# A change to a kernel

A Trainium2 kernel in raw Bass. Each change is traced through the code before it is run; then its result is given, and at the end why.

## The inputs

From the reference program:

~~~python
D_MODEL = 1024
BATCH = 1
SEQ = 256
DEPTH = 2
N_META = 16
A_HEADS = 8
A_HEAD_DIM = 64
KV_LATENT = 128
IDX_HEADS = 8
IDX_DIM = 64
TOPK_MAX = 256
Q_BLOCK = 128
R_HEADS = 4
R_QK_DIM = 64
R_V_DIM = 128
R_CHUNK = 128
ROPE_BASE = 10000.0
N_EXPERTS = 64
N_GROUPS = 8
TOP_GROUPS = 4
TOP_K = 8
D_EXPERT = 256
D_SHARED = 256
ROUTE_SCALE = 2.5
MOE_BLOCK = 128
DN_ALPHA = (2 * DEPTH) ** 0.25
DN_BETA = (8 * DEPTH) ** -0.25
EPS = 1e-6
IN_COLS = (A_HEADS * A_HEAD_DIM, KV_LATENT, IDX_HEADS * IDX_DIM, IDX_DIM, IDX_HEADS,
           R_HEADS * R_QK_DIM, R_HEADS * R_QK_DIM, R_HEADS * R_V_DIM, R_HEADS * R_V_DIM)
D_IN = sum(IN_COLS)
SPLIT_POINTS = tuple(int(v) for v in np.cumsum(IN_COLS)[:-1])
V_COL_START = SPLIT_POINTS[6]
V_COL_END = SPLIT_POINTS[7]
MIX_WIDTH = A_HEADS * A_HEAD_DIM + R_HEADS * R_V_DIM
kernel_name = "hymba_dsa_retnet_deepnorm_moe"
_drawn_inputs = setup_inputs
def setup_inputs(seed: int = 0) -> dict:
    key = jax.random.key(seed)
    ks = jax.random.split(key, 24)
    L = DEPTH
    def nrm(k, shape, scale):
        return jax.random.normal(k, shape, jnp.float32) * scale
    x = nrm(ks[0], (BATCH, SEQ, D_MODEL), 1.0)
    meta_tokens = nrm(ks[1], (N_META, D_MODEL), 1.0)
    w_in = nrm(ks[2], (L, D_MODEL, D_IN), D_MODEL ** -0.5)
    w_in = w_in.at[:, :, V_COL_START:V_COL_END].multiply(DN_BETA)
    w_uk = nrm(ks[3], (L, A_HEADS, A_HEAD_DIM, KV_LATENT), KV_LATENT ** -0.5)
    w_uv = nrm(ks[4], (L, A_HEADS, KV_LATENT, A_HEAD_DIM), KV_LATENT ** -0.5 * DN_BETA)
    kv_norm_w = 1.0 + nrm(ks[5], (L, KV_LATENT), 0.02)
    ret_norm_w = 1.0 + nrm(ks[6], (L, R_HEADS * R_V_DIM), 0.02)
    w_o = nrm(ks[7], (L, MIX_WIDTH, D_MODEL), MIX_WIDTH ** -0.5 * DN_BETA)
    ln1_g = 1.0 + nrm(ks[8], (L, D_MODEL), 0.02)
    ln1_b = nrm(ks[9], (L, D_MODEL), 0.02)
    w_router = nrm(ks[10], (L, D_MODEL, N_EXPERTS), D_MODEL ** -0.5)
    router_bias = nrm(ks[11], (L, N_EXPERTS), 0.01)
    w_gate = nrm(ks[12], (L, N_EXPERTS, D_MODEL, D_EXPERT), D_MODEL ** -0.5)
    w_up = nrm(ks[13], (L, N_EXPERTS, D_MODEL, D_EXPERT), D_MODEL ** -0.5)
    w_down = nrm(ks[14], (L, N_EXPERTS, D_EXPERT, D_MODEL), D_EXPERT ** -0.5 * DN_BETA)
    ws_gate = nrm(ks[15], (L, D_MODEL, D_SHARED), D_MODEL ** -0.5)
    ws_up = nrm(ks[16], (L, D_MODEL, D_SHARED), D_MODEL ** -0.5)
    ws_down = nrm(ks[17], (L, D_SHARED, D_MODEL), D_SHARED ** -0.5 * DN_BETA)
    ln2_g = 1.0 + nrm(ks[18], (L, D_MODEL), 0.02)
    ln2_b = nrm(ks[19], (L, D_MODEL), 0.02)
    return {"x": x, "meta_tokens": meta_tokens, "w_in": w_in, "w_uk": w_uk, "w_uv": w_uv,
            "kv_norm_w": kv_norm_w, "ret_norm_w": ret_norm_w, "w_o": w_o,
            "ln1_g": ln1_g, "ln1_b": ln1_b, "w_router": w_router, "router_bias": router_bias,
            "w_gate": w_gate, "w_up": w_up, "w_down": w_down,
            "ws_gate": ws_gate, "ws_up": ws_up, "ws_down": ws_down,
            "ln2_g": ln2_g, "ln2_b": ln2_b}
def setup_inputs(seed=0):
    import zlib
    import numpy as np
    out = dict(_drawn_inputs(seed))
    spreads = {}
    factors = {'kv_norm_w': 8.0, 'ret_norm_w': 3.068}
    for name, (base, spread) in spreads.items():
        noise = np.random.default_rng([zlib.crc32(name.encode()), seed]).standard_normal(out[name].shape)
        drawn = base * np.exp(spread * noise) if base else spread * noise
        out[name] = __import__('jax').numpy.asarray(drawn.astype(out[name].dtype))
    for name, factor in factors.items():
        out[name] = (out[name] * factor).astype(out[name].dtype)
    return out
~~~

## The kernel

This version passes the check below. Parts that the changes do not touch are left out, as marked.

~~~python
from contextlib import ExitStack
import numpy as np
import concourse.bass as bass
from concourse import mybir
F32 = mybir.dt.float32
I32 = mybir.dt.int32
ALU = mybir.AluOpType
ACT = mybir.ActivationFunctionType
AX = mybir.AxisListType.X
D = 1024
SEQ = 256
DEPTH = 2
META = 16
T = META + SEQ
A_HEADS, A_DIM, LAT = 8, 64, 128
I_HEADS = 8
N_SEL = min(256, SEQ // 4)
R_HEADS, R_QK, R_V = 4, 64, 128
# ... lines 19 to 23 left out
KC = D // 128
CHUNKS = [(0, 16), (16, 128), (144, 128)]
KEYS = [16, 144, 272]
# ... lines 27 to 29 left out
PAIRS = E // 2
# ... lines 31 to 46 left out
IN_COLS = [(1736, 2248), None, (640, 1152), (0, 512), (1224, 1736), (2248, 2760)]
# ... lines 48 to 50 left out
FIRST = [0, META]
def tally(rows):
    at, tables = 0, []
# ... lines 54 to 62 left out
PROJ_ORDER = [["v1", "v2", "v0", "ki", "ckv", "qi0", "qi1", "qi2", "qi3", "qa0", "qa1", "qa2", "qa3",
               "qk1", "qk2", "qk0"] + with_meta(l, ["g1", "g2"], "g0") for l in range(DEPTH)]
ON_DVE = ("ki", "qi1", "qi3")
PROJ = tally(PROJ_ORDER)
PROJ_ACT = tally([[n for n in row if n not in ON_DVE] for row in PROJ_ORDER])
# ... lines 68 to 76 stand in the diff
              (0, 0): {0: (6,), 1: (4, 5), 2: (2, 3)}, (1, 0): {1: (4, 5), 2: (2, 3)}}
TURNED = dict(zip(EVENTS, tally([[(n, half) for n in TURN_ORDER[e] for half in range(1 if n == 0 else 2)] for e in EVENTS])))
FEATURE_ACT = dict(zip(EVENTS, tally([[n for n in TURN_ORDER[e] if n for _ in range(1 if e == "start" else 4)]
# ... lines 80 to 91 left out
SUM_BANKS = [(4,), (0, 1), (2, 3)]
EXTRA_SUMS = [EXTRA * len(row) for row in SUM_ORDER]
SCORED = [3, 5]
SHARED = tally([[1, 2] + ([0] if l == 0 else []) for l in range(DEPTH)])
RET_ORDER = [[1, 2, 0], [1, 2]]
RET = tally(RET_ORDER)
# ... lines 98 to 104 stand in the diff
        [(2, h) for h in range(8)] + [(1, h) for h in range(8)]]
JOB_BASE = [0, 17]
# ... lines 107 to 112 stand in the diff
TENTH_AT = 384
def shape_constants():
    p = np.arange(128)
    c = {"ident": np.eye(128), "ones": np.ones((128, 128)), "alpha": ALPHA * np.eye(128)}
# ... lines 117 to 119 left out
    for n, (t0, w) in enumerate(CHUNKS):
# ... lines 121 to 136 left out
def decoder_kernel(nc, a, out):
    ctx = ExitStack()
    with ctx:
        def sb(name, shape, dt=F32):
            return ctx.enter_context(nc.sbuf_tensor(name, shape, dt))
        def sem(name):
            return ctx.enter_context(nc.semaphore(name))
        def per_layer(name):
            return [sem(f"{name}_{l}") for l in range(DEPTH)]
        bank = [ctx.enter_context(nc.psum_tensor(f"bank{i}", [128, 512], F32)) for i in range(8)]
# ... lines 147 to 153 left out
        ROWS_AT, FEATURES_AT, REGION_AT, REGION = 0, 3 * D, 3 * D + KC * T, 15232
        SMALL_AT = REGION_AT + REGION
# ... lines 156 to 158 left out
        region = arena[:, REGION_AT:SMALL_AT]
        ln_par = sb("ln_par", [128, 2, D])
        const = sb("const", [128, N_CONST])
        wuk, wuv, wr, retn_w = [arena[:, SMALL_AT + j * 512:SMALL_AT + (j + 1) * 512] for j in range(4)]
        wuk = wuk.rearrange("p (j c) -> p j c", j=4)
        wuv = wuv.rearrange("p (h d) -> p h d", h=8)
# ... lines 165 to 176 left out
        neg_max = sb("neg_max", [128, 17])
        row_sum = sb("row_sum", [128, 17])
        row_inv = sb("row_inv", [128, 17])
# ... lines 180 to 187 left out
        mx = carve([("qa", 4 * T), ("qi", 4 * T), ("kw", T), ("kd", T), ("ckvF", T), ("spare", 1360), ("ckv", 3 * 128),
                    ("ckvT", T), ("wi", 24), ("rot", 3 * 512), ("logit", 4 * T), ("v", 3 * 512), ("gate", 3 * 512),
                    ("rl", 2 * T), ("qk", 4 * T), ("lat", 8 * T), ("mask", 416), ("work", T)])
        qaT = mx["qa"].rearrange("p (b t) -> p b t", t=T)
        qiT = mx["qi"].rearrange("p (b t) -> p b t", t=T)
        kwT, kdT, ckvF = mx["kw"], mx["kd"], mx["ckvF"]
        ckv = mx["ckv"].rearrange("p (c f) -> p c f", c=3)
        ckvT = mx["ckvT"]
        wi = mx["wi"].rearrange("p (c h) -> p c h", c=3)
        rot = mx["rot"].rearrange("p (c f) -> p c f", c=3)
        rot_a, rot_b = mx["qk"][:, 0:512], mx["qk"][:, 512:1024]
        v_tok = mx["v"].rearrange("p (c f) -> p c f", c=3)
        gate = mx["gate"].rearrange("p (c f) -> p c f", c=3)
# ... lines 201 to 215 stand in the diff
                    ("gates", 192), ("logitT", T), ("score", 192),
                    ("biased", 192), ("best2", 192), ("grp", 24),
                    ("gt", 192), ("eq", 192), ("rank", 24), ("picked", 192), ("chosen", 192), ("tmp", 192),
                    ("gsum", 3), ("ginv", 3), ("cmax", 1), ("hid0", 256), ("quads", 256)])
        mo.update({name: region[:, at:at + n] for name, at, n in
# ... lines 221 to 251 left out
        k, at = {}, 0
# ... lines 253 to 269 left out
        small_mix = sem("small_mix")
# ... lines 271 to 273 left out
        ln_par_in = sem("ln_par_in")
        ln_cols_in = sem("ln_cols_in")
# ... lines 276 to 283 stand in the diff
        ckv_rstd_ready = sem("ckv_rstd_ready")
# ... lines 285 to 289 left out
        q0_ready = sem("q0_ready")
        index_done = sem("index_done")
        index_relu = sem("index_relu")
# ... lines 293 to 310 left out
        logits_done = sem("logits_done")
        logits_masked = sem("logits_masked")
        max_ready = sem("max_ready")
        exp_done = sem("exp_done")
        inv_ready = sem("inv_ready")
        prob_ready = sem("prob_ready")
        prob_turned = sem("prob_turned")
# ... lines 318 to 326 stand in the diff
        ln_var_ready = sem("ln_var_ready")
# ... lines 328 to 396 left out
        def meta_quads(b, cols, rows=META):
# ... lines 398 to 400 left out
        def _(sp):
            def load_in(l, s, k0=0, k1=KC, arrived=None):
                src = w_in_v[l:l + 1, :, k0:k1, IN_COLS[s][0]:IN_COLS[s][1]].rearrange("l p k n -> (l p) k n")
                sp.dma_start(in_slot(s)[:, k0:k1, :], src).then_inc(arrived or w_in_in[s], 16)
            def load_key(l):
                for c0, c1, at in KEY_PARTS:
                    src = w_in_v[l:l + 1, :, :, c0:c1].rearrange("l p k n -> (l p) k n")
                    sp.dma_start(in_slot(KEY)[:, :, at:at + c1 - c0], src).then_inc(w_in_in[KEY], 16)
            def load_out(l, n):
                src = w_o_v[l:l + 1, :, 4 * n:4 * n + 4, :].rearrange("l p k n -> (l p) k n")
                sp.dma_start(ring[:, 1 + n, :].rearrange("p (k n) -> p k n", k=4), src).then_inc(w_in_in[1 + n], 16)
            def load_part(l, p, at, part, freed=None, user=None):
# ... lines 413 to 416 left out
                src = (gate_v, up_v, down_v)[part][bass.ds(l * PAIRS + p, 1)].rearrange("o p e n -> (o p) e n")
                if s == TENTH:
                    for e in range(2):
                        sp.dma_start(slot(s)[e], src[:, e, :]).then_inc(slot_in[s], 16)
                else:
                    sp.dma_start(slot(s), src).then_inc(slot_in[s], 16)
            def load_tenth_half(l, e):
                src = gate_v[bass.ds(l * PAIRS + 3, 1)].rearrange("o p e n -> (o p) e n")
                sp.dma_start(slot(TENTH)[e], src[:, e, :]).then_inc(slot_in[TENTH], 16)
# ... lines 426 to 449 left out
            for l in range(DEPTH):
                sp.wait_ge(proj_done, PROJ[l]["v0"])
                load_part(l, 0, 0, 0)
                sp.wait_ge(proj_done, PROJ[l]["ckv"])
# ... lines 454 to 456 left out
                sp.wait_ge(proj_done, PROJ[l]["qa3"])
                load_part(l, 1, 1, 0)
                sp.wait_ge(proj_done, PROJ[l]["qk0"])
# ... lines 460 to 466 stand in the diff
                    load_tenth_half(l, 0)
# ... lines 468 to 524 left out
            for n, half, ready, value in ((1, 0, out_ready, 1), (1, 1, out_by_pool, 1), (2, 0, out_ready, 2), (2, 1, out_ready, 3)):
                cols = slice(half * 512, (half + 1) * 512)
                sp.wait_ge(ready, value)
                sp.dma_start(out_v[:, n - 1, cols], h_tok[:, n, cols]).then_inc(out_stored, 16)
            sp.wait_ge(out_stored, 64)
        @block.tensor
        def _(pe):
            ident = k["ident"]
            mm = pe.matmul
# ... lines 534 to 650 left out
            def layer(l):
                before = "start" if l == 0 else (l - 1, 1)
                lo = FIRST[l]
                def evacuated(name):
                    if name in ON_DVE:
                        pe.wait_ge(proj_dve, PROJ_DVE[l][name])
                    else:
                        pe.wait_ge(proj_act, PROJ_ACT[l][name])
# ... lines 659 to 715 left out
                def index_scores(n, first, h0=0, h1=I_HEADS):
                    t0, w = CHUNKS[n]
                    for h in range(h0, h1):
# ... lines 719 to 728 left out
                        elif m == 6:
                            evacuated("qi3")
                        if m >= 4:
                            pe.wait_ge(index_relu, l * 16 + m - 3)
                        r = 64 * (h % 2)
                        keys = kdT if h % 2 else kwT
# ... lines 735 to 790 stand in the diff
                        n = (1, 2, 0)[j]
                        t0, w = CHUNKS[n]
                        if n == 0:
                            pe.wait_ge(olat_ready, LATENT_BASE[l] + len(LATENT[l]) - 1)
                        elif j == 0:
                            pe.wait_ge(logits_masked, jb + len(jobs))
                        hold_here(pe, rot_ready, l * 3 + j + 1)
                        for c in range(4):
# ... lines 799 to 818 stand in the diff
                            earlier = {"qk0": "qk1", "g1": "qk2", "g2": "qk0", "g0": "g1"}
# ... lines 820 to 825 stand in the diff
                    last = mm(bank[RET_BANK[0]][32 * h:32 * h + 32, 0:T - lo], qkT[r:r + 64, 2 + c, 0:32], qkT[r:r + 64, c, lo:T],
                              start=True, stop=True)
                last.then_inc(ret_scores, 1)
                pe.wait_ge(prob_copied, jb + len(jobs))
                for c in range(2):
                    for q0, k0, at, w in ((16, 16, 0, 256), (144, 144, 256, 128)):
                        for e in range(2):
                            r, b = 64 * e, SCORE_BANK[2 * c + e]
# ... lines 834 to 849 stand in the diff
                    if n == 0:
                        for h in range(R_HEADS):
                            rows = slice(32 * h, 32 * h + 32)
                            last = mm(b[rows, 0:128], decayed0[rows, 0:32], v_tok[rows, 0, h * 128:(h + 1) * 128], start=True, stop=True)
# ... lines 854 to 876 left out
                def project_out(n, half, kks):
                    t0, w = CHUNKS[n]
                    for kk in kks:
                        wo = ring[:, 1 + kk // 4, :].rearrange("p (k n) -> p k n", k=4)
                        if n == 0:
                            for q, o in enumerate(meta_quads(OUT_BANKS[0][0], 256)):
                                last = mm(o, mixT[kk][:, 0:w], wo[:, kk % 4, q * 256:(q + 1) * 256],
                                          start=(kk == 0), stop=(kk == KC - 1))
                        else:
# ... lines 886 to 892 stand in the diff
                project_out(1, 0, range(4))
# ... lines 894 to 1046 left out
        def _(act):
            def copy(o, i, s):
                act.activation(o, i, ACT.Copy).then_inc(s, 1)
            def rows_to_features(event, n):
# ... lines 1051 to 1057 left out
                for kk in range(4):
                    act.activation(hT[:, kk, t0:t0 + w], b[:, kk * w:(kk + 1) * w], ACT.Identity,
                                   scale=ln_gT[:, ph, l, kk:kk + 1], bias=ln_bT[:, ph, l, kk:kk + 1]).then_inc(hT_act, 1)
# ... lines 1061 to 1108 left out
            for l in range(DEPTH):
                lo = FIRST[l]
                jobs, jb = JOBS[l], JOB_BASE[l]
                def proj(name):
                    act.wait_ge(proj_done, PROJ[l][name])
                    b = bank[PROJ_BANK[name]]
                    dst = {"v": v_tok, "qk": rot, "g": gate}.get(name[:-1])
                    if dst is not None:
                        n = int(name[-1])
                        if n:
                            last = act.activation(dst[:, n, :], b[:, :], ACT.Copy)
                        elif name == "g0":
                            last = act.activation(gate[:, 0, 0:R_V], b[:, 0:R_V], ACT.Copy)
                        elif name == "v0":
                            act.wait_ge(v_zero, l + 1)
                            for q, o in enumerate(meta_quads(PROJ_BANK[name], 128, 32)):
                                last = act.activation(v_tok[32 * q:32 * q + 32, 0, q * 128:(q + 1) * 128], o, ACT.Copy)
                        else:
                            for q, o in enumerate(meta_quads(PROJ_BANK[name], 128)):
                                last = act.activation(dst[0:META, 0, q * 128:(q + 1) * 128], o, ACT.Copy)
                        last.then_inc(proj_act, 1)
                    elif name == "ckv":
                        copy(ckvF, b[:, 0:T], proj_act)
                    else:
                        copy((qiT if name[:2] == "qi" else qaT)[:, int(name[-1]), lo:T], b[:, 0:T - lo], proj_act)
# ... lines 1134 to 1138 left out
                for n, (t0, w) in enumerate(CHUNKS):
                    if n or l:
                        act.wait_ge(ckv_ssq, l * 3 + n)
                    act.activation(rl[0:w, 0, 0:128], bank[7][0:w, n * 128:(n + 1) * 128], ACT.Square,
                                   accum_out=ssq[0:w, n:n + 1]).then_inc(ckv_ssq, 1)
                proj("qi2")
                act.wait_ge(ckv_ssq, l * 3 + 3)
                def relu(n, first, h0=0, h1=I_HEADS):
                    for h in range(h0, h1):
                        m = first + h
                        act.wait_ge(index_done, l * 16 + m + 1)
                        if m >= 2:
                            act.wait_ge(index_added, l * 16 + m - 1)
# ... lines 1152 to 1198 stand in the diff
                    if j == 0:
                        act.wait_ge(rot_ready, l * 3 + 3)
                    copy(qkT[:, :, t0:t0 + w], bank[ROT_BANK[n]][:, 0:4 * w].rearrange("p (c t) -> p c t", c=4), rot_copied)
                def gate_sigmoid(n):
                    w, cols = (CHUNKS[n][1], 4 * R_V) if n else (128, R_V)
                    if RET[l][n] > 1:
                        act.wait_ge(gate_mul, RET[l][n] - 1)
                    act.wait_ge(proj_act, PROJ_ACT[l][f"g{n}"])
# ... lines 1207 to 1215 stand in the diff
                    t0, w = CHUNKS[n]
                    act.wait_ge(ret_turned, RET[l][n])
                    turned = bank[RET_BANK[n]][:, 0:512 if n else 128].rearrange("p (c t) -> p c t", c=4)
                    copy(qkT[:, :, t0:t0 + w], turned[:, :, 0:w], ret_mix)
# ... lines 1220 to 1233 left out
                act.activation(mo["xg"][:, 0:2 * XG].rearrange("p (a b) -> p a b", b=128), k["ident"].unsqueeze(1).to_broadcast([128, XG // 64, 128]),
                               ACT.Copy, scale=0.0).then_inc(rows_clear, 1)
                def shared_gate(n):
# ... lines 1237 to 1239 left out
                    if n:
# ... lines 1241 to 1243 left out
                        act.activation(gate_up[n], bank[7 - n][:, :], ACT.Copy).then_inc(shared_sig, 1)
# ... lines 1245 to 1267 left out
                else:
                    act.wait_ge(ln_shift_ready, NORM[(l, 1)][1])
                    act.activation(xhat[1][:, 1, 512:D], bank[SUM_BANKS[1][1]][:, :], ACT.Identity, scale=ln_rstd[:, 1:2],
                                   bias=ln_shift[:, 1:2]).then_inc(xhat_act, 1)
        @block.vector
        def _(dve):
            steps = [0]
            def step(ins):
                steps[0] += 1
                ins.then_inc(dve_step, 1)
            def after_steps():
                dve.wait_ge(dve_step, steps[0])
            def rows_to_features(event, n):
# ... lines 1281 to 1287 left out
                if event == "start":
                    dve.tensor_copy(dst, src).then_inc(hT_dve, 1)
# ... lines 1290 to 1447 left out
            def round_(l, r, extra, shared_hidden=None):
                lo = FIRST[l]
# ... lines 1450 to 1482 left out
                def two_pairs(i, first=False, final=False):
                    for u in range(2):
# ... lines 1485 to 1503 left out
                        if rows_last:
                            turned(p + 1, 1 - u, i + 1, first=True)
                two_pairs(0, first=True)
                with dve.Fori(1, PAIRS // 2 - 1) as i:
                    two_pairs(i)
# ... lines 1509 to 1514 stand in the diff
            for l in range(DEPTH):
                lo = FIRST[l]
                jobs, jb = JOBS[l], JOB_BASE[l]
# ... lines 1518 to 1523 left out
                def proj(name):
                    dve.wait_ge(proj_done, PROJ[l][name])
                    dve.tensor_copy(qiT[:, int(name[-1]), lo:T], bank[PROJ_BANK[name]][:, 0:T - lo]).then_inc(proj_dve, 1)
# ... lines 1527 to 1529 left out
                dve.wait_ge(small_mix, l * 64 + 64)
# ... lines 1531 to 1535 left out
                dve.tensor_copy(ckvT, bank[5][:, 0:T]).then_inc(ckvT_ready, 1)
                proj("qi3")
                def choose(n, first):
                    K = KEYS[n]
                    wk = work[:, 0:K]
                    for h in range(I_HEADS):
                        m = first + h
                        dve.wait_ge(index_relu, l * 16 + m + 1)
# ... lines 1544 to 1546 left out
                    dve.wait_ge(index_added, l * 16 + first + 8)
                    for _ in range(N_SEL // 8):
# ... lines 1549 to 1551 left out
                        after_steps()
                    step(dve.tensor_scalar(masks[n], wk, -2e38, NEG, ALU.is_gt, ALU.mult))
                    after_steps()
                    step(dve.tensor_tensor(masks[n], masks[n], causal[n], ALU.min))
                    after_steps()
                dve.wait_ge(const_in, 16)
# ... lines 1558 to 1591 stand in the diff
                    .then_inc(ret_decayed, 1)
# ... lines 1593 to 1711 left out
        def _(pool):
            steps = [0]
            def step(ins):
                steps[0] += 1
                ins.then_inc(pool_step, 1)
            def after_steps():
                pool.wait_ge(pool_step, steps[0])
            step(pool.memset(half_pow[:, :], -0.5))
            after_steps()
            def load_mix(l):
                pool.dma_start(wuk[:, :, :], a["w_uk"][l:l + 1].rearrange("l (j e) d c -> (l e d) j c", e=2)).then_inc(small_mix, 16)
                pool.dma_start(wuv[:, :, :], a["w_uv"][l:l + 1].rearrange("l h c d -> (l c) h d")).then_inc(small_mix, 16)
                pool.dma_start(kvn_w[:, :], a["kv_norm_w"][l:l + 1, :].partition_broadcast(128)).then_inc(small_mix, 16)
                pool.dma_start(retn_w[:, :], a["ret_norm_w"][l:l + 1, :].partition_broadcast(128)).then_inc(small_mix, 16)
# ... lines 1726 to 1884 left out
~~~

## The check

Each version is built for the chip and then run in the instruction-level simulator with its race detector on. The run must end, and the outputs must be finite and agree with the reference within bounds. A version can fail by a data race, a semaphore race, a deadlock, NaN or inf, wrong values, a read of memory that it has not written, or a refusal by the build. The simulator fills memory that was never written with NaN and refuses most reads of bytes that still belong to an earlier tile.

## Change 1, to the kernel above

~~~diff
--- before.py
+++ after.py
@@ -68,9 +68,10 @@
 PROJ_DVE = tally([[n for n in row if n in ON_DVE] for row in PROJ_ORDER])
 PROJ_BANK = {"v1": 6, "v2": 5, "v0": 2, "ki": 3, "ckv": 4, "qi0": 0, "qi1": 1, "qi2": 2, "qi3": 3, "qa0": 0, "qa1": 1,
              "qa2": 2, "qa3": 3, "qk1": 0, "qk2": 1, "qk0": 0, "g1": 1, "g2": 0, "g0": 1}
-FILL = [{2: ("qk2", 0, 4), 4: ("qk2", 4, 8), 6: ("qk0", 0, 8), 8: ("g1", 0, 4), 10: ("g1", 4, 8), 12: ("g2", 0, 4),
-         14: ("g2", 4, 8)} for l in range(DEPTH)]
-FILL[0][16] = ("g0", 0, 8)
+FILL = [[[("qk2", 0, 3)], [("qk2", 3, 6)], [("qk2", 6, 8), ("qk0", 0, 4)], [("qk0", 4, 8), ("g1", 0, 2)], [("g1", 2, 5)],
+         [("g1", 5, 8)], [("g2", 0, 3)], [("g2", 3, 6)], [("g2", 6, 8)], [("g0", 0, 8)]],
+        [[("qk2", 0, 3)], [("qk2", 3, 6)], [("qk2", 6, 8), ("qk0", 0, 4)], [("qk0", 4, 8), ("g1", 0, 2)], [("g1", 2, 5)],
+         [("g1", 5, 8)], [("g2", 0, 3)], [("g2", 3, 6)], [("g2", 6, 8)]]]
 EVENTS = ["start", (0, 0), (0, 1), (1, 0)]
 TURN_ORDER = {"start": [1, 2, 0], (0, 0): [0, 1, 2], (0, 1): [1, 2, 0], (1, 0): [1, 2]}
 TURN_BANKS = {"start": {1: (5, 7), 2: (0, 1), 0: (7,)}, (0, 1): {1: (5, 7), 2: (0, 1), 0: (7,)},
@@ -98,7 +99,6 @@
 RET_ALL = [RET[l][RET_ORDER[l][-1]] for l in range(DEPTH)]
 RET_BANK = {1: 4, 2: 5, 0: 6}
 SCORE_BANK = [4, 5, 2, 3]
-OUT_A_BANK = [0, 1, 7, 0]
 ROT_BANK = {1: 2, 2: 3, 0: 6}
 DEC = 256 + 128
 JOBS = [with_meta(0, [], (0, None)) + [(2, h) for h in range(8)] + [(1, h) for h in range(8)],
@@ -107,6 +107,13 @@
 LATENT = [[(0, [0])] + [(g + 1, list(range(1 + 4 * g, 5 + 4 * g))) for g in range(4)],
           [(g + 1, list(range(4 * g, 4 * g + 4))) for g in range(4)]]
 LATENT_BASE = [0, 5]
+STEPS = [[[0]] + [[m, m + 1] for m in range(1, 17, 2)], [[m, m + 1] for m in range(0, 16, 2)]]
+def group_of(l, m):
+    return next((at, group, members) for at, (group, members) in enumerate(LATENT[l]) if m in members)
+def slot_of(l, m):
+    return (m - 1 if l == 0 else m) % 8
+KV = ["k0", "k1", "k2", "k3", "v1", "v2", "v0"]
+KV_BANK = {"k0": 4, "k1": 5, "k2": 6, "k3": 7, "v1": 1, "v2": 2, "v0": 3}
 CONSTS = [("ident", 128), ("ones", 128), ("alpha", 128), ("cos", 96), ("sin", 96), ("decay", 4 * DEC), ("decay0", T),
           ("causal", 144 + 272), ("causal0", 16), ("iota_t", T), ("tri", 64), ("quarter", 1), ("gate_at", PAIRS)]
 N_CONST = sum(n for _, n in CONSTS)
@@ -201,15 +208,21 @@
         rl = mx["rl"].rearrange("p (b t) -> p b t", t=T)
         sg_tmp = mx["rl"][:, 0:512]
         qkT = mx["qk"].rearrange("p (b t) -> p b t", t=T)
-        latT = mx["lat"].rearrange("p (h t) -> p h t", t=T)
+        keyT = mx["lat"][:, 0:4 * T].rearrange("p (j t) -> p j t", t=T)
+        val = mx["lat"][:, 4 * T:4 * T + 1024].rearrange("p (c n) -> p c n", c=2)
+        val0 = region[:, 4480:4608].rearrange("p (g d) -> p g d", g=2)
         masks = {1: mx["mask"][:, 0:144], 2: mx["mask"][:, 144:416]}
         work = mx["work"]
         mixT = [qaT[:, b, :] for b in range(4)] + [qkT[:, b, :] for b in range(4)]
-        pT = region[:, 1088:4160].rearrange("p (g j q) -> p g j q", g=2, j=3)
+        pT = region[:, 1088:3136].rearrange("p (g j q) -> p g j q", g=2, j=2)
+        pT0 = region[:, 3136:3392].rearrange("p (g q) -> p g q", g=2)
         ret_stats = region[:, 4160:4232].rearrange("p (c f) -> p c f", c=12)
         decayed = region[:, 2624:4160].rearrange("p (h n) -> p h n", h=4)
         decayed0 = region[:, 1088:1088 + T]
-        logit = mx["logit"].rearrange("p (b t) -> p b t", t=T)
+        logits_of = [mx["logit"].rearrange("p (b t) -> p b t", t=T), region[:, 3392:3392 + 4 * T].rearrange("p (b t) -> p b t", t=T)]
+        def logit(l, m):
+            s = slot_of(l, m)
+            return logits_of[s // 4][:, s % 4, :]
         o_ret = rot
         xhat = [region[:, at:at + 3072].rearrange("p (b n) -> p b n", b=3) for at in (9143, 9192)]
         mo = carve([("xg", XG_ROOM), ("xgT", 2 * 1024), ("slot7", 2048), ("selg", 2 * T), ("left", T),
@@ -276,8 +289,10 @@
         proj_done = sem("proj_done")
         proj_act = sem("proj_act")
         proj_dve = sem("proj_dve")
-        lat_done = sem("lat_done")
-        lat_ready = sem("lat_ready")
+        wuk_turned = sem("wuk_turned")
+        wuk_ready = sem("wuk_ready")
+        kv_done = sem("kv_done")
+        kv_ready = sem("kv_ready")
         ckv_turned = sem("ckv_turned")
         ckv_ssq = sem("ckv_ssq")
         ckv_var_ready = sem("ckv_var_ready")
@@ -318,9 +333,7 @@
         prob_copied = sem("prob_copied")
         olat_done = sem("olat_done")
         olat_ready = sem("olat_ready")
-        out_a_done = sem("out_a_done")
         w_o_half_used = sem("w_o_half_used")
-        out_a_ready = sem("out_a_ready")
         mix_done = sem("mix_done")
         sums_done = sem("sums_done")
         extra_done = per_layer("extra_done")
@@ -460,7 +473,7 @@
                 load_part(l, 1, 1, 1)
                 sp.wait_ge(proj_done, PROJ[l][PROJ_ORDER[l][-1]])
                 load_part(l, 1, 1, 2)
-                sp.wait_ge(out_a_done, l * 4 + 4)
+                sp.wait_ge(olat_done, LATENT_BASE[l] + len(LATENT[l]))
                 sp.dma_start(wsd, wsd_v[l:l + 1].rearrange("l p j n -> (l p) j n")).then_inc(ws_down_in, 16)
                 if l == 1:
                     sp.wait_ge(ret_decayed, l * 5 + 5)
@@ -735,56 +748,92 @@
                         mm(bank[4 + m % 4][:, 0:KEYS[n]], qiT[r:r + 64, h // 2, t0:t0 + w], keys[r:r + 64, 0:KEYS[n]],
                            start=True, stop=True).then_inc(index_done, 1)
                 index_scores(2, 0)
+                pe.wait_ge(small_mix, l * 64 + 64)
+                for j in range(4):
+                    last = pe.transpose(bank[1][:, j * 128:(j + 1) * 128], wuk[:, j, :], ident)
+                last.then_inc(wuk_turned, 1)
                 pe.wait_ge(w_in_in[QA], l * 16 + 16)
                 project_features("qa0", QA, 0, 128, lo)
+                pe.wait_ge(wuk_ready, l + 1)
                 project_features("qa1", QA, 128, 128, lo)
                 project_features("qa2", QA, 256, 128, lo)
                 index_scores(1, 8, 0, 4)
                 project_features("qa3", QA, 384, 128, lo)
                 index_scores(1, 8, 4)
-                pe.wait_ge(small_mix, l * 64 + 64)
-                for h in range(A_HEADS):
-                    if h < 4:
-                        pe.wait_ge(index_relu, l * 16 + 13 + h)
-                    else:
-                        pe.wait_ge(lat_ready, l * 8 + h - 3)
-                    if h % 2 == 0:
-                        evacuated(f"qa{h // 2}")
-                    r = 64 * (h % 2)
-                    mm(bank[4 + h % 4][:, 0:T - lo], wuk[r:r + 64, h // 2, :], qaT[r:r + 64, h // 2, lo:T],
-                       start=True, stop=True).then_inc(lat_done, 1)
+                for j in range(4):
+                    pe.wait_ge(index_relu, l * 16 + 13 + j)
+                    mm(bank[KV_BANK[f"k{j}"]][:, 0:T], wuk[:, j, :], ckvT, start=True, stop=True).then_inc(kv_done, 1)
+                evacuated("qa3")
+                for n in (1, 2):
+                    t0, w = CHUNKS[n]
+                    mm(bank[KV_BANK[f"v{n}"]][:, :], ckvT[:, t0:t0 + w], wuv.rearrange("p h d -> p (h d)"), start=True, stop=True)\
+                        .then_inc(kv_done, 1)
+                for i in range(4):
+                    last = mm(bank[KV_BANK["v0"]][32 * i:32 * i + 32, 0:128], ckvT[:, 0:32], wuv[:, i::4, :], start=True, stop=True)
+                last.then_inc(kv_done, 1)
                 pe.wait_ge(w_in_in[QK], l * 16 + 16)
                 project_tokens("qk1")
                 jobs, jb = JOBS[l], JOB_BASE[l]
-                def logits(m):
-                    n, h = jobs[m]
-                    if m >= 2:
-                        pe.wait_ge(logits_masked, jb + m - 1)
-                    elif m == 0:
-                        pe.wait_ge(lat_ready, l * 8 + 8)
-                    t0, w = CHUNKS[n]
+                def logits(ms):
+                    n = jobs[ms[0]][0]
+                    if ms[0] >= 2:
+                        pe.wait_ge(logits_masked, jb + ms[-1] - 1)
+                    elif ms[0] == 1:
+                        pe.wait_ge(logits_masked, jb + 1)
+                    else:
+                        pe.wait_ge(kv_ready, l * len(KV) + len(KV))
                     if n == 0:
                         pe.wait_ge(q0_ready, 1)
-                    q = work[:, 0:128] if n == 0 else latT[:, h, t0:t0 + w]
-                    mm(bank[2 + m % 2][:, 0:KEYS[n]], q, ckvT[:, 0:KEYS[n]], start=True, stop=True).then_inc(logits_done, 1)
+                        for j in range(4):
+                            last = mm(bank[2][32 * j:32 * j + 32, 0:16], work[:, 32 * j:32 * j + 32], keyT[:, j, 0:16], start=True, stop=True)
+                        last.then_inc(logits_done, 1)
+                        return
+                    t0, w = CHUNKS[n]
+                    for m in ms:
+                        h = jobs[m][1]
+                        r = 64 * (h % 2)
+                        mm(bank[2 + m % 2][:, 0:KEYS[n]], qaT[r:r + 64, h // 2, t0:t0 + w], keyT[r:r + 64, h // 2, 0:KEYS[n]],
+                           start=True, stop=True).then_inc(logits_done, 1)
                 def turn_probs(m):
                     n, _ = jobs[m]
+                    at, group, members = group_of(l, m)
                     pe.wait_ge(prob_ready, jb + m + 1)
                     if m >= 2:
                         pe.wait_ge(prob_copied, jb + m - 1)
-                    for j in range(n + 1):
+                    b = bank[4 + m % 2]
+                    for j in range(1, n + 1):
                         t0, w = CHUNKS[j]
-                        last = pe.transpose(bank[4 + m % 2][0:w, j * 128:(j + 1) * 128], logit[:, m % 4, t0:t0 + w], ident)
+                        last = pe.transpose(b[:, (j - 1) * 128:j * 128], logit(l, m)[:, t0:t0 + w], ident)
+                    if m == members[-1]:
+                        for i in range(4):
+                            src = logit(l, m) if n == 0 else logits_of[slot_of(l, m) // 4][:, i, :]
+                            last = mm(b[32 * i:32 * i + 32, 256:384], src[:, 0:32], ident, start=True, stop=True)
                     last.then_inc(prob_turned, 1)
-                def out_latent(at, group, members):
-                    n, cols = jobs[members[0]][0], 128 * len(members)
+                def out_heads(at, group, members):
+                    n, g = jobs[members[0]][0], group % 2
                     pe.wait_ge(prob_copied, jb + members[-1] + 1)
                     if at >= 2:
                         pe.wait_ge(olat_ready, LATENT_BASE[l] + at - 1)
-                    for j in range(n + 1):
-                        w = CHUNKS[j][1]
-                        last = mm(bank[7 - group % 2][:, 0:cols], ckv[0:w, j, :], pT[0:w, group % 2, j, 0:cols],
-                                  start=(j == 0), stop=(j == n))
+                    elif at and jobs[0][0] == 0:
+                        pe.wait_ge(olat_ready, 1)
+                    o = bank[7 - g]
+                    if n == 0:
+                        for h in range(A_HEADS):
+                            i, r = 32 * (h % 4), 64 * (h % 2)
+                            last = mm(bank[7 - h // 2 % 2][r:r + 64, 16 * (h // 4):16 * (h // 4) + 16], val0[i:i + 16, h // 4, :],
+                                      pT0[i:i + 16, g, 16 * h:16 * h + 16], start=True, stop=True)
+                        last.then_inc(olat_done, 1)
+                        return
+                    for a in range(2):
+                        for e in range(2):
+                            i, r, h = 32 * (2 * a + e), 64 * e, jobs[members[2 * a + e]][1]
+                            mm(o[r:r + 64, a * 128:(a + 1) * 128], val0[i:i + 16, h // 4, :], pT0[i:i + 16, g, :],
+                               start=True, stop=False)
+                        for j in range(n):
+                            for e in range(2):
+                                r, h, c = 64 * e, jobs[members[2 * a + e]][1], 128 * (2 * a + e)
+                                last = mm(o[r:r + 64, a * 128:(a + 1) * 128], val[:, j, 64 * h:64 * h + 64], pT[:, g, j, c:c + 128],
+                                          start=False, stop=(j == n - 1))
                     last.then_inc(olat_done, 1)
                 def turn_rotated(js):
                     for j in js:
@@ -799,20 +848,11 @@
                             last = pe.transpose(bank[ROT_BANK[n]][:, c * w:(c + 1) * w], rot[0:w, n, c * 128:(c + 1) * 128],
                                                 ident[0:w, 0:w])
                         last.then_inc(rot_turned, 1)
-                for m in range(len(jobs) + 4):
-                    if m < len(jobs):
-                        logits(m)
-                    if m == len(jobs) + 2:
-                        turn_rotated((0, 1))
-                    if 0 <= m - 3 < len(jobs):
-                        turn_probs(m - 3)
-                    if m == len(jobs) + 3:
-                        turn_rotated((2,))
-                    for at, (group, members) in enumerate(LATENT[l]):
-                        if members[-1] == m - 4:
-                            out_latent(at, group, members)
-                    if m in FILL[l]:
-                        name, k0, k1 = FILL[l][m]
+                steps = STEPS[l]
+                for s in range(len(steps) + 1):
+                    if s < len(steps):
+                        logits(steps[s])
+                    for name, k0, k1 in FILL[l][s]:
                         if k0 == 0:
                             if name == "g1":
                                 pe.wait_ge(w_in_in[G], l * 16 + 16)
@@ -820,6 +860,16 @@
                             if name in earlier:
                                 evacuated(earlier[name])
                         project_tokens(name, k0, k1)
+                    for at, (group, members) in enumerate(LATENT[l]):
+                        if s >= 2 and members[-1] == steps[s - 2][-1]:
+                            out_heads(at, group, members)
+                    if s == len(steps):
+                        turn_rotated((0, 1))
+                    if s:
+                        for m in steps[s - 1]:
+                            turn_probs(m)
+                turn_rotated((2,))
+                out_heads(len(LATENT[l]) - 1, *LATENT[l][-1])
                 pe.wait_ge(rot_copied, l * 3 + 3)
                 for h in range(R_HEADS):
                     r, c = 64 * (h % 2), h // 2
@@ -834,16 +884,6 @@
                             last = mm(bank[b][:, at:at + w], qkT[r:r + 64, 2 + c, k0:k0 + 128], qkT[r:r + 64, c, q0:T],
                                       start=True, stop=True)
                     last.then_inc(ret_scores, 1)
-                evacuated(PROJ_ORDER[l][-1])
-                evacuated("g2")
-                pe.wait_ge(olat_ready, LATENT_BASE[l] + len(LATENT[l]))
-                for h in range(A_HEADS):
-                    r = 64 * (h % 2)
-                    if h == 6:
-                        pe.wait_ge(out_a_ready, l * 4 + 1)
-                    last = mm(bank[OUT_A_BANK[h // 2]][r:r + 64, 0:T - lo], wuv[:, h, :], latT[:, h, lo:T], start=True, stop=True)
-                    if h % 2:
-                        last.then_inc(out_a_done, 1)
                 def ret_values(n):
                     t0, w = CHUNKS[n]
                     b = bank[RET_BANK[n]]
@@ -886,7 +926,9 @@
                             last = mm(bank[OUT_BANKS[n][half]][0:w, :], mixT[kk][:, t0:t0 + w],
                                       wo[:, kk % 4, half * 512:(half + 1) * 512], start=(kk == 0), stop=(kk == KC - 1))
                     return last
-                pe.wait_ge(out_a_ready, l * 4 + 4)
+                evacuated(PROJ_ORDER[l][-1])
+                evacuated("g2")
+                pe.wait_ge(olat_ready, LATENT_BASE[l] + len(LATENT[l]))
                 pe.wait_ge(w_in_in[KEY], l * 48 + 48)
                 if l == 0:
                     project_out(0, 0, range(4))
@@ -1152,47 +1194,55 @@
                         act.activation(rl[:, m % 2, 0:KEYS[n]], bank[4 + m % 4][:, 0:KEYS[n]], ACT.Relu)\
                             .then_inc(index_relu, 1)
                 relu(2, 0)
+                act.wait_ge(wuk_turned, l + 1)
+                copy(wuk.rearrange("p j c -> p (j c)"), bank[1][:, :], wuk_ready)
                 for b in range(3):
                     proj(f"qa{b}")
                 relu(1, 8, 0, 4)
                 proj("qa3")
                 relu(1, 8, 4)
-                for h in range(A_HEADS):
-                    act.wait_ge(lat_done, l * 8 + h + 1)
-                    copy(latT[:, h, lo:T], bank[4 + h % 4][:, 0:T - lo], lat_ready)
+                for at, name in enumerate(KV):
+                    act.wait_ge(kv_done, l * len(KV) + at + 1)
+                    b = bank[KV_BANK[name]]
+                    if name[0] == "k":
+                        copy(keyT[:, at, :], b[:, 0:T], kv_ready)
+                    elif name == "v0":
+                        copy(val0[:, :, :], b[:, 0:128].rearrange("p (g d) -> p g d", g=2), kv_ready)
+                    else:
+                        copy(val[:, int(name[1]) - 1, :], b[:, :], kv_ready)
                 proj("qk1")
                 def probs(m):
                     n, h = jobs[m]
-                    at = next(j for j, (_, members) in enumerate(LATENT[l]) if m in members)
-                    group, members = LATENT[l][at]
+                    at, group, members = group_of(l, m)
                     act.wait_ge(prob_turned, jb + m + 1)
                     if at >= 2 and m == members[0]:
                         act.wait_ge(olat_done, LATENT_BASE[l] + at - 1)
                     b, c = bank[4 + m % 2], 128 * members.index(m)
-                    first = act.activation(pT[0:16, group % 2, 0, c:c + 128], b[0:16, 0:128], ACT.Copy)
-                    if n == 0:
-                        first.then_inc(prob_copied, 1)
-                    else:
-                        act.activation(pT[:, group % 2, 1:n + 1, c:c + 128],
-                                       b[:, 128:(n + 1) * 128].rearrange("p (j q) -> p j q", j=n),
-                                       ACT.Copy).then_inc(prob_copied, 1)
+                    if n:
+                        last = act.activation(pT[:, group % 2, 0:n, c:c + 128], b[:, 0:n * 128].rearrange("p (j q) -> p j q", j=n), ACT.Copy)
+                    if m == members[-1]:
+                        last = act.activation(pT0[:, group % 2, :], b[:, 256:384], ACT.Copy)
+                    last.then_inc(prob_copied, 1)
                 def job_probs(m):
-                    return logit[:, m % 4, 0:KEYS[jobs[m][0]]]
-                filled = {m + 1: name for m, (name, _, k1) in FILL[l].items() if k1 == KC}
-                for m in range(len(jobs) + 3):
-                    if m < len(jobs):
-                        x = job_probs(m)
-                        act.wait_ge(max_ready, jb + m + 1)
-                        act.activation(x, x, ACT.Exp, bias=neg_max[:, m:m + 1], scale=A_DIM ** -0.5,
-                                       accum_out=row_sum[:, m:m + 1]).then_inc(exp_done, 1)
-                    if 1 <= m <= len(jobs):
-                        x = job_probs(m - 1)
-                        act.wait_ge(inv_ready, jb + m)
-                        act.activation(x, x, ACT.Copy, scale=row_inv[:, m - 1:m]).then_inc(prob_ready, 1)
-                    if m in filled:
-                        proj(filled[m])
-                    if 2 <= m < len(jobs) + 2:
-                        probs(m - 2)
+                    return logit(l, m)[:, 0:KEYS[jobs[m][0]]]
+                steps = STEPS[l]
+                for s in range(len(steps) + 1):
+                    if s < len(steps):
+                        for m in steps[s]:
+                            x = job_probs(m)
+                            act.wait_ge(max_ready, jb + m + 1)
+                            act.activation(x, x, ACT.Exp, bias=neg_max[:, m:m + 1], scale=A_DIM ** -0.5,
+                                           accum_out=row_sum[:, m:m + 1]).then_inc(exp_done, 1)
+                        for m in steps[s]:
+                            x = job_probs(m)
+                            act.wait_ge(inv_ready, jb + m + 1)
+                            act.activation(x, x, ACT.Copy, scale=row_inv[:, m:m + 1]).then_inc(prob_ready, 1)
+                    for name, _, k1 in FILL[l][s]:
+                        if k1 == KC:
+                            proj(name)
+                    if s:
+                        for m in steps[s - 1]:
+                            probs(m)
                 for j, n in enumerate((1, 2, 0)):
                     t0, w = CHUNKS[n]
                     act.wait_ge(rot_turned, l * 3 + j + 1)
@@ -1207,9 +1257,6 @@
                     act.activation(sg_tmp[0:w, 0:cols], gate[0:w, n, 0:cols], ACT.Sigmoid).then_inc(gate_sig, 1)
                 act.wait_ge(index_added, l * 16 + 16)
                 gate_sigmoid(RET_ORDER[l][0])
-                for b in range(4):
-                    act.wait_ge(out_a_done, l * 4 + b + 1)
-                    copy(mixT[b][:, lo:T], bank[OUT_A_BANK[b]][:, 0:T - lo], out_a_ready)
                 for n in RET_ORDER[l][1:]:
                     gate_sigmoid(n)
                 for n in RET_ORDER[l]:
@@ -1509,6 +1556,7 @@
                 two_pairs(PAIRS // 2 - 1, final=True)
             step(dve.memset(ssq[:], 1.0))
             step(dve.memset(ret_mv[:], 1.0))
+            step(dve.memset(logit(0, 0)[:, 0:32], 0.0))
             after_steps()
             for n in (1, 2, 0):
                 rows_to_features("start", n)
@@ -1558,34 +1606,41 @@
                 choose(2, 0)
                 choose(1, 8)
                 if l == 0:
-                    dve.wait_ge(lat_ready, 8)
-                    dve.tensor_copy(work[:, 0:128].rearrange("p (h q) -> p h q", h=8), latT[:, :, 0:16]).then_inc(q0_ready, 1)
-                for m in range(len(jobs) + 4):
-                    if m < len(jobs):
+                    q0 = work[:, 0:128].rearrange("p (j q) -> p j q", j=4)
+                    dve.wait_ge(proj_act, PROJ_ACT[0]["qa3"])
+                    step(dve.memset(work[:, 0:128], 0.0))
+                    after_steps()
+                    step(dve.tensor_copy(q0[0:64, :, 0:16], qaT[0:64, :, 0:16]))
+                    after_steps()
+                    dve.tensor_copy(q0[64:128, :, 16:32], qaT[64:128, :, 0:16]).then_inc(q0_ready, 1)
+                steps_of = STEPS[l]
+                for s in range(len(steps_of) + 2):
+                    for m in steps_of[s] if s < len(steps_of) else []:
                         n = jobs[m][0]
                         dve.wait_ge(logits_done, jb + m + 1)
-                        if m >= 4:
-                            dve.wait_ge(prob_turned, jb + m - 3)
+                        if m >= 8:
+                            dve.wait_ge(prob_turned, jb + (m - 8 if l == 0 else m - 8) // 4 * 4 + 4 + (1 if l == 0 and m > 8 else 0))
                         K = KEYS[n]
-                        dve.tensor_tensor_reduce(logit[:, m % 4, 0:K], bank[2 + m % 2][:, 0:K],
+                        dve.tensor_tensor_reduce(logit(l, m)[:, 0:K], bank[2 + m % 2][:, 0:K],
                                                  k["causal0"] if n == 0 else masks[n], 1.0, -3e38, ALU.add, ALU.max,
                                                  row_max[:, m:m + 1]).then_inc(logits_masked, 1)
                         dve.wait_ge(logits_masked, jb + m + 1)
                         dve.tensor_scalar(neg_max[:, m:m + 1], row_max[:, m:m + 1], -(A_DIM ** -0.5), None, ALU.mult)\
                             .then_inc(max_ready, 1)
-                    if 1 <= m <= len(jobs):
-                        dve.wait_ge(exp_done, jb + m)
-                        dve.reciprocal(row_inv[:, m - 1:m], row_sum[:, m - 1:m]).then_inc(inv_ready, 1)
+                    for m in steps_of[s] if s < len(steps_of) else []:
+                        dve.wait_ge(exp_done, jb + m + 1)
+                        dve.reciprocal(row_inv[:, m:m + 1], row_sum[:, m:m + 1]).then_inc(inv_ready, 1)
                     for at, (group, members) in enumerate(LATENT[l]):
-                        if members[-1] == m - 4:
+                        if s >= 2 and members[-1] == steps_of[s - 2][-1]:
                             n = jobs[members[0]][0]
                             dve.wait_ge(olat_done, LATENT_BASE[l] + at + 1)
                             src = bank[7 - group % 2]
                             if n == 0:
-                                o, i_ = latT[:, :, 0:16], src[:, 0:128].rearrange("p (h q) -> p h q", h=8)
+                                step(dve.tensor_copy(qaT[:, 1::2, 0:16], bank[6][:, 0:32].rearrange("p (j q) -> p j q", j=2)))
+                                o, i_ = qaT[:, ::2, 0:16], src[:, 0:32].rearrange("p (j q) -> p j q", j=2)
                             else:
-                                t0, h0 = CHUNKS[n][0], jobs[members[0]][1]
-                                o, i_ = latT[:, h0:h0 + 4, t0:t0 + 128], src[:, :].rearrange("p (h q) -> p h q", h=4)
+                                t0, j0 = CHUNKS[n][0], jobs[members[0]][1] // 2
+                                o, i_ = qaT[:, j0:j0 + 2, t0:t0 + 128], src[:, 0:256].rearrange("p (j q) -> p j q", j=2)
                             dve.tensor_copy(o, i_).then_inc(olat_ready, 1)
                 dve.wait_ge(ret_scores, l * 3 + 1)
                 dve.tensor_tensor(decayed0[:, 0:T - lo], bank[RET_BANK[0]][:, 0:T - lo], k["decay0"][:, lo:T], ALU.mult)\
~~~

### Trace

1. Inventory, in diff order.
- `FILL` becomes per-step lists; `STEPS`, `group_of`, `slot_of`, `KV`, `KV_BANK` are new; `OUT_A_BANK` goes.
- `latT` becomes `keyT` and `val`; `val0` is 4480:4608, `pT` 1088:3136, `pT0` 3136:3392, and a second logits block is 3392:4480.
- Semaphores: `wuk_turned`, `wuk_ready`, `kv_done`, `kv_ready` in; `lat_*` and `out_a_*` out.
- SP: the `wsd` load waits on `olat_done`.
- PE: wuk transposes, K/V matmuls, paired logits, `out_heads`. ACT and DVE follow; DVE adds a memset and writes outputs into `qaT`.

2. Addresses. Carve sums: qi 1088, kw 2176, kd 2448, ckvF 2720, spare 2992, ckv 4352, ckvT 4736, wi 5008, rot 5032, logit 6568, v 7656, gate 9192, rl 10728, qk 11272, lat 12360, mask 14536, work 14952, end 15224 of 15232. `keyT` plus `val` take 1088+1024 = 2112 of lat's 2176. Logits slots 4..7 cover 3392:4480, which is spare and ckv chunk 0; `val0` lies in ckv chunk 1. ckv's only old late reader, `out_latent`, is removed, and its transposes precede `ckvT`. The new regions do not overlap each other.

3. wuk. Is it overwritten while read? PE waits `small_mix` l*64+64 and transposes four blocks into bank 1; the last gives `wuk_turned`. ACT waits l+1 and copies back; PE waits `wuk_ready` before `qa1` reuses bank 1. Matmuls complete in program order, so the last increment covers four reads. The bank's earlier `qi1` was read by DVE; the wait inside `index_scores` for h=2 is probably there but left out. Scores cannot use `qiT` block 1 without it.

4. K/V. `k0..k3` use banks 4..7; `index_relu` l*16+13+j frees the bank of score m=12+j. v1, v2, v0 use banks 1, 2, 3 after `evacuated("qa3")`, and ACT evacuates qa1 and qa2 before qa3. Is `ckvT` written? `relu` at m needs `index_added`, which appears to come from `choose`, and DVE issues that after the `ckvT` copy; its increment line is not printed. Bank 5, source of that copy, is also overwritten by score m=1, so a wait must exist there.

5. Layout. `keyT` block j is wukᵀ against ckvT: rows 0:64 head 2j, 64:128 head 2j+1. `qaT[r:r+64, h // 2]` matches. `val0` row 32i+t holds heads i and i+4 through `wuv[:, i::4, :]`; `out_heads` reads i=32*(h%4), g=h//4. The output [32,128] against a [128,2,64] moving operand has 128 columns on both sides; the Trainium skill does not state a builder rule on dimension count.

6. Meta job. DVE zeroes work 0:128, copies even heads to columns 0:16 and odd to 16:32, with `after_steps` between. PE writes bank 2 rows 32j..32j+31, so row = 16h+q, and `pT0[.., 16*h:16*h+16]` agrees. Are columns 16:32 of the logits row unwritten when `src[:, 0:32]` is read? Job 0 is slot (0-1)%8 = 7, address 4208, and `dve.memset(logit(0, 0)[:, 0:32], 0.0)` covers 4208:4240. Later jobs write at least 144 columns.

7. Slot reuse. l=1, m=8 waits prob_turned 17+4, freeing the group 0..3; m=12 waits 17+8. l=0, m=8 (slot 7, held by job 0) waits 4; m=9 waits 5, group 1..4 turned; m=12 waits 9, more than needed; m=16 waits 13, job 12 turned in s=7 while m=16 belongs to s=8. The extra waits never point ahead: m=12 is in step 6 and job 8 is turned at s=5.

8. Bank reuse in logits: [1,2] waits 1; [3,4] waits 3, so banks 3 and 2 are read; l=1 [2,3] waits 17+2. Last [15,16] waits 15. `turn_probs(4)` at s=3 waits prob_copied 3, supplied by ACT at s=2.

9. Group schedule. l=0 ends 0,4,8,12,16 are steps 0,2,4,6,8: PE emits at s=2,4,6,8 and the last after the loop; DVE runs to s=10. l=1 ends at steps 1,3,5,7: PE s=3,5,7 then after; DVE to s=9. `FILL` has 10 and 9 lists, matching len+1. ACT first member of at=2 (m=5, s=4) waits olat_done 1, given at PE s=2; at=3 (m=9, s=6) waits 2, given at s=4. In l=1, m=8 at s=5 waits base+1, given at s=3. Fill evacuations: g1 at s=3 needs qk2, projected by ACT at s=2; g2 at s=6 needs qk0 from s=3; g0 at s=9 needs g1 from s=5. No circular wait appears.

10. Output accumulation. Per a, both e halves start with K=16, then add j terms. The halves occupy different quadrants. The a=1 `start=True` clears bank bits, but a=0 has finished; data stay. Do different row tiles collide? The skill's PSUM page says different row tiles of one tiling mode in one bank × quadrant raise an error. Row 0 goes to partitions 0:64, row 32 to 64:128, then full-K matmuls intervene before rows 64 and 96. In the meta job h=2,3 go to bank 6, while h=4 shares row 0 with h=0 in bank 7. Each bank × quadrant sees one row tile there. Group at=1 uses bank 6 and waits olat_ready 1, which follows both DVE copies on a FIFO queue.

11. DVE writes to `qaT`. Bank 7 gives blocks 0 and 2, bank 6 blocks 1 and 3, as the slices say. For n=2, heads 0..3 write blocks 0,1 columns 144:272; pending logits read other heads or columns 16:144. Meta columns were already taken into work.

12. Tail. Removed waits: `out_a_ready` (banks and mixT), olat, last g, g2. The latter three now stand before `project_out`; `olat_ready` base+len covers all `qaT` writes. `turn_rotated((2,))` writes bank 6 after base+len-1, while the last group is bank 7. `decayed` and `decayed0` overlie pT, pT0 and slots, but DVE waits `ret_scores`, issued by PE after the last `out_heads`. `wsd`, wherever it lies over lat or wuv, is freed by final `olat_done`, since all key, value and wuv reads precede it. The intermediate retention lines are partly left out.

13. Weighing. No printed line gives a fault. The riskiest new access is the 32-column read of slot 7, closed by the start memset; next is the row-tile spread, closed by the bank choice `7 - h // 2 % 2`. Residual risk lies in unseen users of spare and in operand shape checks. The forecast is that the version passes.

Verdict before the run: it passes the check (chance of passing: 76 in 100).

### Result

The version failed with a data race.

~~~text
PsumBankConflict: PSUM bank conflict (core 0): PE WRITE(bank6) and the earlier PE WRITE(bank6) both use PSUM bank 6, partitions 0-31, and nothing orders them: the earlier instruction is PE instruction #285 and engine PE is only synchronized with PE instructions through #279. PSUM collision: two Tensor Engine matmuls from different row tiles (stationary operands at SBUF partitions 0 and 64, tiling mode 32x64) write the same PSUM bank quadrant (partitions 0-63 and 0-63) without ordering. The PE array runs different row tiles of one tiling mode concurrently; on trn2 this is NRT error 1004 (PSUM_COLLISION) at 4 or more fp32 columns per matmul and silently wrong sums at 1-2 columns.
Prior Instruction I-1016 :  PE Matmult wait:S[olat_ready]>=1 out=[dt.float32@bank6_set:[[512, 64], [1, 128]]] in=[dt.float32@arena_set+8512:[[22528, 16], [1, 128]], dt.float32@arena_set+9728:[[22528, 16], [1, 64]]] start_tensor_calc=True stop_tensor_calc=False tile_size=(32, 64) tile_position=(0, 0) 
Current Instruction I-1022 :  PE Matmult out=[dt.float32@bank6_set+128:[[512, 64], [1, 128]]] in=[dt.float32@arena_set+1450304:[[22528, 16], [1, 128]], dt.float32@arena_set+1451520:[[22528, 16], [1, 64]]] start_tensor_calc=True stop_tensor_calc=False tile_size=(32, 64) tile_position=(64, 0) 
~~~

## Trying a fix

The message names two TensorE writes of bank 6, partitions 0-63. Prior I-1016 starts a=0, e=0: `val0` row 0, columns 0:128, waiting `olat_ready` 1. Current I-1022 is a=1, e=0: row 64, columns 128:256. Between them stand the e=1 start and four full-K products for n=2. The added `out_heads` reads row 32*(2*a+e) but writes partitions from 64*e, so rows 0/64 share two quadrants and rows 32/96 the others. Step 10 took the full-K products as separation; the message shows PE synchronized only through #279, before #285. A repair can put a completion wait between the halves. No further semaphore can be allocated, so `wuk_turned`, raised only by PE, counts the a=0 halves too: five per layer. The meta job already separates row tiles by bank.

~~~diff
--- before.py
+++ after.py
@@ -826,4 +826,6 @@
                         return
                     for a in range(2):
+                        if a:
+                            pe.wait_ge(wuk_turned, l * 5 + 1 + group)
                         for e in range(2):
                             i, r, h = 32 * (2 * a + e), 64 * e, jobs[members[2 * a + e]][1]
@@ -835,4 +837,6 @@
                                 last = mm(o[r:r + 64, a * 128:(a + 1) * 128], val[:, j, 64 * h:64 * h + 64], pT[:, g, j, c:c + 128],
                                           start=False, stop=(j == n - 1))
+                        if a == 0:
+                            last.then_inc(wuk_turned, 1)
                     last.then_inc(olat_done, 1)
                 def turn_rotated(js):
@@ -1195,5 +1199,5 @@
                             .then_inc(index_relu, 1)
                 relu(2, 0)
-                act.wait_ge(wuk_turned, l + 1)
+                act.wait_ge(wuk_turned, l * 5 + 1)
                 copy(wuk.rearrange("p j c -> p (j c)"), bank[1][:, :], wuk_ready)
                 for b in range(3):
~~~

Layer 0 counts 1 for the transposes and 2 to 5 for its groups; layer 1 counts 6, then 7 to 10. Each PE wait follows its increment in issue order, and ACT's waits for 1 and 6 count increments that precede all later ones on PE, so sharing should not race. No semaphore is added. The risk left is a second fault hidden by the early stop, such as an unseen user of the slots in `spare`. Chance of passing: 77 in 100.

The patched version passed the check.

The run confirms the cause: with the wait between the halves the version passed, and no second fault appeared. It was not run on a chip. The patch cures the fault with a real completion wait. "No further semaphore can be allocated" rests on left-out lines. The layout of `val0` and `pT0` is another place to mend, with one row tile per output half.

## Why change 1 failed

The deciding rule is on the Trainium skill's PSUM page: different row tiles of one tiling mode must not write one bank × quadrant at the same time, and the hardware does not restrict this, so software must order them. Queue order on TensorE is not that order.

Before the change the removed `out_latent` took `ckv[0:w, j, :]`, with operands that always start at partition 0, and the removed head products used all 128 rows of `wuv[:, h, :]`. No bank there received two different row tiles, so no wait was needed.

Measured row-tile collisions do give error 1004 or wrong sums. Whether the five matmuls in between would keep this pair apart on a chip was not tried.

The trace in hindsight. Step 10 went wrong. It quoted the right rule and then closed the question with "then full-K matmuls intervene before rows 64 and 96". That treats issue distance as ordering, while the check did not count the matmuls in between. Its "a=0 has finished" rests on the same issue order, with no wait behind it. The patched version leaves them where they are and passes once a completion wait follows them.

The printed lines suffice: `32 * (2 * a + e)` beside `64 * e` in the same `o`, with no wait inside the a loop. The meta branch, whose `bank[7 - h // 2 % 2]` separates the row tiles by bank, showed by contrast what the other branch lacked.

Step 13 repeated the error: it called the row-tile spread "closed by the bank choice", which exists only in the n == 0 branch. Its statement that no printed line gives a fault is also false. The meta finding in step 10 and the slot counts of step 7 hold.

To carry over. When matmuls with fewer than 128 contraction rows are placed at several operand start partitions, list row tile against output bank × quadrant for every branch. Within one tiling mode, require one row tile per bank × quadrant, or a semaphore wait or an explicit drain between them; matmuls issued in between are not a wait.
